# Re-staggering the K rotary, high/low split and half-swap steps across the round schedule on the Vector, Scalar and Sync queues

A Trainium2 kernel in raw Bass, reviewed for correctness before it was run.

## The reference

~~~python
import math
import jax, jax.numpy as jnp
from jax import lax
import numpy as np
D_MODEL = 2048
BATCH = 1
SEQ = 512
DEPTH = 1
MIX_WIDTH = D_MODEL
ATTN_WIDTH = MIX_WIDTH // 2
POOL_WIDTH = MIX_WIDTH - ATTN_WIDTH
HEAD_DIM = 64
N_ATTN_HEADS = ATTN_WIDTH // (2 * HEAD_DIM)
ROT_DIM = HEAD_DIM // 4
ROPE_THETA = 500000.0
POOL_WINDOWS = (2, 4, 8, 16)
N_POOL_GROUPS = len(POOL_WINDOWS)
POOL_GROUP = POOL_WIDTH // N_POOL_GROUPS
IN_WIDTH = 4 * ATTN_WIDTH + 2 * POOL_WIDTH
Q_BLOCK = 128
EPS = 1e-6
kernel_name = 'hybrid_diffattn_pool_block'
def lambda_init(layer_idx):
    return 0.8 - 0.6 * math.exp(-0.3 * (layer_idx - 1))
def rms_norm(x, w):
    xf = x.astype(jnp.float32)
    y = xf * lax.rsqrt(jnp.mean(xf * xf, axis=-1, keepdims=True) + EPS)
    return (y * w.astype(jnp.float32)).astype(x.dtype)
def rope_partial(t, cos, sin):
    half = ROT_DIM // 2
    tf = t.astype(jnp.float32)
    t1 = tf[..., :half]
    t2 = tf[..., half:ROT_DIM]
    out = jnp.concatenate([t1 * cos - t2 * sin, t2 * cos + t1 * sin, tf[..., ROT_DIM:]], axis=-1)
    return out.astype(t.dtype)
def diff_attention(q, k, v, q_norm_w, k_norm_w, lq1, lk1, lq2, lk2, subln_w, lam_init):
    B, S, _ = q.shape
    H, d = N_ATTN_HEADS, HEAD_DIM
    q = rms_norm(q.reshape(B, S, H, 2, d), q_norm_w)
    k = rms_norm(k.reshape(B, S, H, 2, d), k_norm_w)
    pos = jnp.arange(S, dtype=jnp.float32)
    inv_freq = ROPE_THETA ** (-jnp.arange(0, ROT_DIM, 2, dtype=jnp.float32) / ROT_DIM)
    ang = pos[:, None] * inv_freq[None, :]
    cos = jnp.cos(ang)[None, :, None, None, :]
    sin = jnp.sin(ang)[None, :, None, None, :]
    q = rope_partial(q, cos, sin)
    k = rope_partial(k, cos, sin)
    vh = v.reshape(B, S, H, 2 * d).transpose(0, 2, 1, 3)
    kt = k.transpose(0, 2, 3, 1, 4)
    nb = S // Q_BLOCK
    qb = q.reshape(B, nb, Q_BLOCK, H, 2, d).transpose(1, 0, 3, 4, 2, 5)
    f32 = jnp.float32
    lam = (jnp.exp(jnp.sum(lq1.astype(f32) * lk1.astype(f32)))
           - jnp.exp(jnp.sum(lq2.astype(f32) * lk2.astype(f32))) + lam_init)
    scale = 1.0 / math.sqrt(d)
    def block(qblk):
        s = jnp.einsum('bhcqd,bhckd->bhcqk', qblk, kt).astype(f32) * scale
        p = jax.nn.softmax(s, axis=-1)
        a = p[:, :, 0] - lam * p[:, :, 1]
        return jnp.einsum('bhqk,bhke->bhqe', a.astype(vh.dtype), vh)
    o = lax.map(block, qb)
    o = o.transpose(1, 0, 3, 2, 4).reshape(B, S, H, 2 * d)
    o = rms_norm(o, subln_w) * (1.0 - lam_init)
    return o.reshape(B, S, ATTN_WIDTH)
def centred_mean(u, w):
    B, S, C = u.shape
    lo = w // 2
    hi = w - 1 - lo
    up = jnp.pad(u.astype(jnp.float32), ((0, 0), (lo + 1, hi), (0, 0)))
    c = lax.cumsum(up, axis=1)
    total = c[:, w:w + S] - c[:, :S]
    pos = jnp.arange(S)
    cnt = (jnp.minimum(pos + hi, S - 1) - jnp.maximum(pos - lo, 0) + 1).astype(jnp.float32)
    return total / cnt[None, :, None]
def multiscale_pool(u, w_pool, pool_scale):
    B, S, _ = u.shape
    ug = u.reshape(B, S, N_POOL_GROUPS, POOL_GROUP)
    diffs = [centred_mean(ug[:, :, g], w) - ug[:, :, g].astype(jnp.float32)
             for g, w in enumerate(POOL_WINDOWS)]
    dg = jnp.stack(diffs, axis=2).astype(u.dtype)
    y = jnp.einsum('bsgc,gcd->bsgd', dg, w_pool).reshape(B, S, POOL_WIDTH)
    return y * pool_scale
def setup_inputs(seed: int = 0) -> dict:
    key = jax.random.key(seed)
    ks = jax.random.split(key, 14)
    nrm = jax.random.normal
    f32 = jnp.float32
    x = nrm(ks[0], (BATCH, SEQ, D_MODEL), f32)
    norm_w = 1.0 + 0.02 * nrm(ks[1], (DEPTH, D_MODEL), f32)
    w_in = nrm(ks[2], (DEPTH, D_MODEL, IN_WIDTH), f32) * D_MODEL ** -0.5
    q_norm_w = 1.0 + 0.02 * nrm(ks[3], (DEPTH, HEAD_DIM), f32)
    k_norm_w = 1.0 + 0.02 * nrm(ks[4], (DEPTH, HEAD_DIM), f32)
    lambda_q1 = 0.1 * nrm(ks[5], (DEPTH, HEAD_DIM), f32)
    lambda_k1 = 0.1 * nrm(ks[6], (DEPTH, HEAD_DIM), f32)
    lambda_q2 = 0.1 * nrm(ks[7], (DEPTH, HEAD_DIM), f32)
    lambda_k2 = 0.1 * nrm(ks[8], (DEPTH, HEAD_DIM), f32)
    subln_w = 1.0 + 0.02 * nrm(ks[9], (DEPTH, 2 * HEAD_DIM), f32)
    w_pool = nrm(ks[10], (DEPTH, N_POOL_GROUPS, POOL_GROUP, POOL_GROUP), f32) * POOL_GROUP ** -0.5
    pool_scale = 1.0 + 0.02 * nrm(ks[11], (DEPTH, POOL_WIDTH), f32)
    w_out = nrm(ks[12], (DEPTH, MIX_WIDTH, D_MODEL), f32) * MIX_WIDTH ** -0.5
    return {'x': x, 'norm_w': norm_w, 'w_in': w_in, 'q_norm_w': q_norm_w, 'k_norm_w': k_norm_w,
            'lambda_q1': lambda_q1, 'lambda_k1': lambda_k1, 'lambda_q2': lambda_q2, 'lambda_k2': lambda_k2,
            'subln_w': subln_w, 'w_pool': w_pool, 'pool_scale': pool_scale, 'w_out': w_out}
def reference(x, norm_w, w_in, q_norm_w, k_norm_w, lambda_q1, lambda_k1, lambda_q2, lambda_k2,
              subln_w, w_pool, pool_scale, w_out):
    A, P = ATTN_WIDTH, POOL_WIDTH
    for l in range(DEPTH):
        h = rms_norm(x, norm_w[l])
        proj = h @ w_in[l]
        q, k, v, g_a, u_p, g_p = jnp.split(proj, [A, 2 * A, 3 * A, 4 * A, 4 * A + P], axis=-1)
        attn = diff_attention(q, k, v, q_norm_w[l], k_norm_w[l], lambda_q1[l], lambda_k1[l],
                              lambda_q2[l], lambda_k2[l], subln_w[l], lambda_init(l + 1))
        pool = multiscale_pool(u_p, w_pool[l], pool_scale[l])
        mixed = jnp.concatenate([attn * jax.nn.silu(g_a), pool * jax.nn.silu(g_p)], axis=-1)
        x = x + mixed @ w_out[l]
    return x
_drawn_inputs = setup_inputs
def setup_inputs(seed=0):
    import zlib
    import numpy as np
    out = dict(_drawn_inputs(seed))
    spreads = {}
    factors = {'norm_w': 3.41,
     'q_norm_w': 7.305,
     'k_norm_w': 8.0,
     'lambda_q1': 8.0,
     'lambda_q2': 3.2,
     'lambda_k2': 4.922,
     'subln_w': 8.0,
     'pool_scale': 8.0}
    for name, (base, spread) in spreads.items():
        noise = np.random.default_rng([zlib.crc32(name.encode()), seed]).standard_normal(out[name].shape)
        drawn = base * np.exp(spread * noise) if base else spread * noise
        out[name] = __import__('jax').numpy.asarray(drawn.astype(out[name].dtype))
    for name, factor in factors.items():
        out[name] = (out[name] * factor).astype(out[name].dtype)
    return out
~~~

## The kernel before

This version passed the check below.

Parts that the change does not touch are left out, as marked.

~~~python
import math
from contextlib import ExitStack
import concourse.bass as bass
from concourse import mybir
F32 = mybir.dt.float32
F32R = mybir.dt.float32r
ALU = mybir.AluOpType
ACT = mybir.ActivationFunctionType
AX_X = mybir.AxisListType.X
P = 128
HEAD_DIM = 64
N_WINDOWS = 4
EPS = 1e-6
LAMBDA_INIT = 0.2
PAD = 8
RAW_SLOTS = 4
W_SLOTS = 4
def hybrid_block(nc, x, norm_w, w_in, q_norm_w, k_norm_w, lq1, lk1, lq2, lk2, subln_w, w_pool,
                 pool_scale, w_out, identity, pair_ones, rope_cos, rope_sin, inv_count, out):
    SEQ, D = x.shape
    KT = D // P
    ST = SEQ // P
    A = w_in.shape[1] // 6
    GC = 256
    ROUNDS = A // GC
    UNITS, HALVES = 24, 48
    G_UNITS, G_HALVES = 4, 8
    IN_HALVES = ROUNDS * HALVES
    NC = 512
    CHUNKS = D // NC
    C_UNITS, C_HALVES = KT // 2, KT
    START = 1
    CREDIT = ST + START
    ITEMS = 2 * ST
    SCALE = 1.0 / math.sqrt(HEAD_DIM)
    XW = SEQ + 2 * PAD
    K, Q, V, GA, U, GP = range(6)
    COLUMNS = (A, 0, 2 * A, 3 * A, 4 * A, 5 * A)
    with ExitStack() as ctx:
        def sb(name, shape, dt=F32):
            return ctx.enter_context(nc.sbuf_tensor(name, shape, dt))
        def sem(name):
            return ctx.enter_context(nc.semaphore(name))
# ... lines 44 to 89 left out
        row_inv = sb("row_inv", [P, 2])
        coef = sb("coef", [P, 1])
        ps = ctx.enter_context(nc.psum_tensor("ps", [P, 8, 512], F32))
        S0, TB, OB = 4, 6, 7
        OUT_BANKS = ((0, 1, TB, OB), (2, 3, S0, S0 + 1))
        x_rows = mixed[:, :].rearrange("p (t n) -> p t n", t=ST)
        norm_row = work[:, 0:D]
        norm_source = work[0:1, D:2 * D]
        def wk(i):
            return work[:, i * 2 * XW:(i + 1) * 2 * XW].rearrange("p (c n) -> p c n", c=2)[:, :, PAD:PAD + SEQ]
        def wk_cols(i, a, b):
            return work[:, i * 2 * XW:(i + 1) * 2 * XW].rearrange("p (c n) -> p c n", c=2)[:, :, a:b]
        def twice(t):
            return t[:, :].unsqueeze(1).to_broadcast([P, 2, SEQ])
        const_in = sem("const_in")
        lam_loaded = sem("lam_loaded")
        norm_row_in = sem("norm_row_in")
        x_in = [sem(f"x_in{i}") for i in range(ST)]
        norm_spread, rstd_squared = sem("norm_spread"), sem("rstd_squared")
        ident_in, q_moved, k_moved = sem("ident_in"), sem("q_moved"), sem("k_moved")
        q_low_ready, squares_low_ready = sem("q_low_ready"), sem("squares_low_ready")
        x_squared, x_rms_ready, x_normed = sem("x_squared"), sem("x_rms_ready"), sem("x_normed")
        x_transposed, h_hi_ready, h_lo_ready = sem("x_transposed"), sem("h_hi_ready"), sem("h_lo_ready")
        setup_step, lam_summed, lam_exped = sem("setup_step"), sem("lam_summed"), sem("lam_exped")
        raw_in = [sem(f"raw_in{i}") for i in range(RAW_SLOTS)]
        w_hi_ready, w_lo_ready, w_used = sem("w_hi_ready"), sem("w_lo_ready"), sem("w_used")
        wp_in, inv_in, scale_in = sem("wp_in"), sem("inv_in"), sem("scale_in")
        squares_ready, squares_summed, log_ready, rstd_ready = (
            sem("squares_ready"), sem("squares_summed"), sem("log_ready"), sem("rstd_ready"))
        qk_normed, dve_step = sem("qk_normed"), sem("dve_step")
        qk_rotated, qk_hi_ready, k_low_ready = sem("qk_rotated"), sem("qk_hi_ready"), sem("k_low_ready")
        evacuated = sem("evacuated")
        v_transposed, v_hi_ready, v_lo_ready = sem("v_transposed"), sem("v_hi_ready"), sem("v_lo_ready")
        scored, max_ready, exp_done, attn_ready = sem("scored"), sem("max_ready"), sem("exp_done"), sem("attn_ready")
        at_transposed, at_hi_ready, at_lo_ready = sem("at_transposed"), sem("at_hi_ready"), sem("at_lo_ready")
        head_done, head_normed, head_mixed = sem("head_done"), sem("head_normed"), sem("head_mixed")
        wp_hi_ready, wp_lo_ready = sem("wp_hi_ready"), sem("wp_lo_ready")
        diff_ready, diff_hi_ready, diff_lo_ready = sem("diff_ready"), sem("diff_hi_ready"), sem("diff_lo_ready")
        pool_done, pool_mixed = sem("pool_done"), sem("pool_mixed")
        m_hi_ready, m_lo_ready = sem("m_hi_ready"), sem("m_lo_ready")
        res_in = [sem(f"res_in{i}") for i in range(CHUNKS)]
        out_tile_done, out_added, out_stored = sem("out_tile_done"), sem("out_added"), sem("out_stored")
        w_in_rows = w_in.rearrange("(k p) n -> p k n", p=P)
        w_out_rows = w_out.rearrange("(k p) n -> p k n", p=P)
        x_tiles = x.rearrange("(t p) n -> p t n", p=P)
        out_tiles = out.rearrange("(t p) n -> p t n", p=P)
        block = ctx.enter_context(nc.Block())
        @block.sync
        def _(sp):
            for t in range(ST):
                sp.dma_start(x_rows[:, t, :], x_tiles[:, t, :]).then_inc(x_in[t], 16)
            def load_in(unit, rnd):
                g, j = divmod(unit, G_UNITS)
                sp.dma_start(raw[:, unit % RAW_SLOTS, :].rearrange("p (k n) -> p k n", k=4),
                             w_in_rows[:, 4 * j:4 * j + 4, bass.ds(rnd * GC + COLUMNS[g], GC)]
                             ).then_inc(raw_in[unit % RAW_SLOTS], 16)
            def load_out(j, chunk):
                sp.dma_start(raw[:, j % RAW_SLOTS, :].rearrange("p (k n) -> p k n", k=2),
                             w_out_rows[:, 2 * j:2 * j + 2, bass.ds(chunk * NC, NC)]
                             ).then_inc(raw_in[j % RAW_SLOTS], 16)
            for unit in range(RAW_SLOTS):
                load_in(unit, 0)
            for dst, src in ((ones_pair[:, :], pair_ones), (cos_t[:, :], rope_cos),
                             (sin_t[:, :], rope_sin), (sw[:, :], subln_w),
                             (qw[0:64, :], q_norm_w), (qw[64:128, :], q_norm_w),
                             (kw[0:64, :], k_norm_w), (kw[64:128, :], k_norm_w)):
                sp.dma_start(dst, src).then_inc(const_in, 16)
            for n, src in enumerate((lq1, lq2, lk1, lk2)):
                sp.dma_start(lam_in[:, n, :], src.to_broadcast([P, HEAD_DIM])).then_inc(lam_loaded, 16)
            def swap_halves(unit, rnd):
                if unit == 11:
                    sp.wait_ge(q_low_ready, rnd * 2 + 2)
                    sp.dma_start(q_stack[64:128, 0].bitcast(F32), q_low[0:64].bitcast(F32)).then_inc(q_moved, 16)
                    sp.dma_start(q_stack[0:64, 1].bitcast(F32), q_low[64:128].bitcast(F32)).then_inc(q_moved, 16)
                if unit == 9:
                    sp.wait_ge(qk_hi_ready, rnd * 4 + 2)
                    sp.dma_start(kh_twice[64:128, 0].bitcast(F32), kh_twice[0:64, 0].bitcast(F32)).then_inc(k_moved, 16)
                    sp.dma_start(kh_twice[0:64, 1].bitcast(F32), kh_twice[64:128, 1].bitcast(F32)).then_inc(k_moved, 16)
                    sp.wait_ge(k_low_ready, rnd * 2 + 2)
                    sp.dma_start(kl_twice[64:128, 0].bitcast(F32), kl_twice[0:64, 0].bitcast(F32)).then_inc(k_moved, 16)
                    sp.dma_start(kl_twice[0:64, 1].bitcast(F32), kl_twice[64:128, 1].bitcast(F32)).then_inc(k_moved, 16)
            with sp.Fori(0, ROUNDS - 1) as r:
                for unit in range(UNITS):
                    sp.wait_ge(w_lo_ready, r * HALVES + 2 * unit + 2)
                    nxt = unit + RAW_SLOTS
                    if nxt < UNITS:
                        load_in(nxt, r)
                    else:
                        load_in(nxt - UNITS, r + 1)
                    swap_halves(unit, r)
            r = ROUNDS - 1
            for unit in range(UNITS):
                sp.wait_ge(w_lo_ready, r * HALVES + 2 * unit + 2)
                nxt = unit + RAW_SLOTS
                if nxt < UNITS:
                    load_in(nxt, r)
                else:
                    load_out(nxt - UNITS, 0)
                swap_halves(unit, r)
            for j in range(C_UNITS):
                sp.wait_ge(w_lo_ready, IN_HALVES + 2 * j + 2)
                nxt = j + RAW_SLOTS
                load_out(nxt % C_UNITS, nxt // C_UNITS)
                if j % 2 == 1:
                    c = j // 2
                    sp.wait_ge(m_lo_ready, ST * (c + 1))
                    sp.dma_start(x_rows_of(mixed, c, ST, SEQ), x_tiles[:, :, c * NC:(c + 1) * NC]
                                 ).then_inc(res_in[c], 16)
            with sp.Fori(1, CHUNKS - 1) as c:
                for j in range(C_UNITS):
                    sp.wait_ge(w_lo_ready, c * C_HALVES + IN_HALVES + 2 * j + 2)
                    nxt = j + RAW_SLOTS
                    if nxt < C_UNITS:
                        load_out(nxt, c)
                    else:
                        load_out(nxt - C_UNITS, c + 1)
                    if j == 3:
                        sp.wait_ge(out_added, c * ST + CREDIT)
                        sp.dma_start(out_tiles[:, :, bass.ds((c - 1) * NC, NC)],
                                     mixed[:, bass.ds((c - 1) * (ST * SEQ), ST * SEQ)].rearrange(
                                         "p (t n) -> p t n", t=ST)).then_inc(out_stored, 16)
            c = CHUNKS - 1
            for j in range(C_UNITS - RAW_SLOTS):
                sp.wait_ge(w_lo_ready, c * C_HALVES + IN_HALVES + 2 * j + 2)
                load_out(j + RAW_SLOTS, c)
            sp.wait_ge(out_added, c * ST + CREDIT)
            sp.dma_start(out_tiles[:, :, (c - 1) * NC:c * NC],
                         x_rows_of(mixed, c - 1, ST, SEQ)).then_inc(out_stored, 16)
            for t in range(ST):
                sp.wait_ge(out_added, c * ST + CREDIT + t + 1)
                sp.dma_start(out_tiles[:, t, c * NC:(c + 1) * NC],
                             x_rows_of(mixed, c, ST, SEQ)[:, t, :]).then_inc(out_stored, 16)
            sp.wait_ge(out_stored, 16 * (CHUNKS - 1 + ST))
        @block.gpsimd
        def _(pool):
            pool.wait_ge(norm_row_in, 16)
            nc.gpsimd.partition_broadcast(norm_row, norm_source, P).then_inc(norm_spread, 1)
        @block.tensor
        def _(pe):
            for t in range(ST):
                pe.wait_ge(x_normed, t + 1)
                if t == 0:
                    pe.wait_ge(ident_in, 16)
                for b in range(2):
                    if t >= 2:
                        pe.wait_ge(h_lo_ready, 2 * (t - 2) + b + 1)
                    bank = 4 * (t % 2) + 2 * b
                    for i in range(8):
                        last = nc.tensor.transpose(ps[:, bank + i // 4, (i % 4) * P:(i % 4 + 1) * P],
# ... lines 239 to 381 left out
        def _(act):
            act.dma_start(norm_source, norm_w).then_inc(norm_row_in, 16)
            act.dma_start(ident[:, :], identity).then_inc(ident_in, 16)
            nc.scalar.preload_act_table(ACT.Sqrt)
            for started in (evacuated, rstd_ready):
                act.sem_inc(started, START)
            act.wait_ge(setup_step, 1)
            def x_high(t, b):
                act.wait_ge(x_transposed, 2 * t + b + 1)
                bank = 4 * (t % 2) + 2 * b
                nc.scalar.copy(h_hi[:, 8 * b:8 * b + 8, t * P:(t + 1) * P],
                               ps[:, bank:bank + 2, :].rearrange("p b (k s) -> p (b k) s", s=P)
                               ).then_inc(h_hi_ready, 1)
            def x_stats(t):
                act.wait_ge(x_in[t], 16)
                nc.scalar.activation(at_hi[:, :, :].rearrange("p t n -> p (t n)"), x_rows[:, t, :], ACT.Square,
                                     accum_out=x_ss[:, t:t + 1]).then_inc(x_squared, 1)
                act.wait_ge(x_squared, t + 1)
                nc.scalar.activation(x_rms[:, t:t + 1], x_ss[:, t:t + 1], ACT.Sqrt, bias=eps_t[:, :],
                                     scale=1.0 / D).then_inc(x_rms_ready, 1)
            def split_high(h, rnd, base=0, rounds=HALVES):
                unit, part = divmod(h, 2)
                if part == 0:
                    act.wait_ge(raw_in[unit % RAW_SLOTS],
                                (rnd * (rounds // 2 // RAW_SLOTS) + (base // 2 + unit) // RAW_SLOTS + 1) * 16)
                if h >= W_SLOTS or base:
                    act.wait_ge(w_used, rnd * rounds + base + h - W_SLOTS + 1)
                nc.scalar.copy(w_hi[:, h % W_SLOTS, :], raw[:, unit % RAW_SLOTS, part * 512:part * 512 + 512]
                               ).then_inc(w_hi_ready, 1)
            x_stats(0)
            x_stats(1)
            for t in range(ST):
                x_high(t, 0)
                if t + 2 < ST:
                    x_stats(t + 2)
                x_high(t, 1)
                if t == ST - 2:
                    split_high(0, 0)
                    split_high(1, 0)
            for h in range(2, W_SLOTS):
                split_high(h, 0)
            act.wait_ge(lam_summed, 1)
            nc.scalar.activation(lam_exp[:, :], lam_sum[:, :], ACT.Exp).then_inc(lam_exped, 1)
            def rstd(dst, src, width, count):
                act.wait_ge(squares_summed, count)
                nc.scalar.activation(dst, src, ACT.Ln, bias=eps_t[:, :], scale=1.0 / width).then_inc(log_ready, 1)
                act.wait_ge(log_ready, count)
                nc.scalar.activation(dst, dst, ACT.Exp, scale=-0.5).then_inc(rstd_ready, 1)
            def squares(full, high, src):
                nc.scalar.activation(full, src, ACT.Square).then_inc(squares_ready, 1)
                nc.scalar.activation(high, src, ACT.Square).then_inc(squares_ready, 1)
            def mixed_high(k):
                act.wait_ge(w_used, IN_HALVES - G_HALVES + k // 2 + 1)
                if k < 8:
                    act.wait_ge(head_mixed, k + 1 + START)
                else:
                    act.wait_ge(pool_mixed, k - 7 + START)
                nc.scalar.copy(h_hi[:, k, :], mixed[:, k * SEQ:(k + 1) * SEQ]).then_inc(m_hi_ready, 1)
            def act_round(r, last_round=False):
                for m in range(1, HALVES + 1):
                    if m in (8, 16):
                        n = m // 8 - 1
                        if n == 0:
                            nc.scalar.preload_act_table_set(LN_EXP)
                        act.wait_ge(w_used, r * HALVES + m)
                        if n == 0:
                            act.wait_ge(pool_mixed, r * 2 + START)
                        squares(wk(3 * n), sq_hi, ps[:, 2 * n:2 * n + 2, :])
                    if m in (10, 18):
                        n = int(m == 18)
                        rstd(wk(3 * n), ps[:, S0:S0 + 2, :], HEAD_DIM, r * 4 + n + 1)
                        if n == 0:
                            act.wait_ge(rstd_ready, r * 4 + 1 + START)
                            nc.scalar.activation(wk(1), wk(0), ACT.Square).then_inc(rstd_squared, 1)
                    if m in (15, 22):
                        n = int(m == 22)
                        act.wait_ge(qk_rotated, r * 2 + n + 1)
                        for c in range(2):
                            rows = slice(64 * c, 64 * c + 64)
                            nc.scalar.copy((kh_twice, q_stack)[n][rows, c], wk(0)[rows]).then_inc(qk_hi_ready, 1)
                    split_high(m + 3, r)
                    if m == 4:
                        act.wait_ge(wp_lo_ready, r + START)
                        act.wait_ge(pool_mixed, r * 2 + START)
                        act.dma_start(wp_raw[:, :].rearrange("p (k n) -> p k n", k=2),
                                      w_pool[:, bass.ds(r * 2, 2), :]).then_inc(wp_in, 16)
                        act.dma_start(inv_cnt[:, :], inv_count[bass.ds(r, 1), :].to_broadcast([P, SEQ])
                                      ).then_inc(inv_in, 16)
                        act.dma_start(p_scale[:, :], pool_scale[:, bass.ds(r * 2, 2)]).then_inc(scale_in, 16)
                    if m == 24:
                        act.wait_ge(w_used, r * HALVES + 24)
                        act.wait_ge(diff_lo_ready, r + START)
                        nc.scalar.copy(wk(4), ps[:, 0:2, :]).then_inc(evacuated, 1)
                    if m == 26:
                        act.wait_ge(q_moved, r * 32 + 32)
                        for h in range(2):
                            act.wait_ge(v_transposed, r * 2 + h + 1)
                            nc.scalar.copy(v_hi[:, h, :], ps[:, TB + h, :]).then_inc(v_hi_ready, 1)
                    if m == 33:
                        nc.scalar.preload_act_table(ACT.Silu)
                        act.wait_ge(w_used, r * HALVES + 32)
                        act.wait_ge(head_mixed, r * 2 + START)
                        nc.scalar.activation(gate[:, :, :], ps[:, 2:4, :], ACT.Silu).then_inc(evacuated, 1)
                        nc.scalar.preload_act_table_set(LN_EXP)
                    i, odd = divmod(m - 26, 2)
                    if 0 <= i <= ITEMS and not odd:
                        if i >= 1:
                            act.wait_ge(at_transposed, r * ITEMS + i)
                            if i - 1 == ST:
                                act.wait_ge(head_done, r * 2 + 1)
                            t = (i - 1) % ST
                            nc.scalar.copy(at_hi[:, :, t * P:(t + 1) * P],
                                           ps[:, TB, :].rearrange("p (t s) -> p t s", t=ST)
                                           ).then_inc(at_hi_ready, 1)
                        if i < ITEMS:
                            act.wait_ge(max_ready, r * ITEMS + i + 1)
                            for c in range(2):
                                nc.scalar.activation(probs[:, c, :], ps[:, S0 + c, :], ACT.Exp,
                                                     bias=neg_max[:, c:c + 1], scale=SCALE,
                                                     accum_out=row_sum[:, c:c + 1]).then_inc(exp_done, 1)
                    if m in (39, 44):
                        h = int(m == 44)
                        act.wait_ge(head_done, r * 2 + h + 1)
                        act.wait_ge(head_mixed, r * 2 + h + START)
                        act.wait_ge(scored, r * ITEMS + ITEMS)
                        squares(head_out[:, :], hsq_hi, ps[:, OB, :])
                    if m == 41:
                        act.wait_ge(wp_in, r * 16 + 16)
                        nc.scalar.copy(wp_hi, wp_raw[:, :]).then_inc(wp_hi_ready, 1)
                    if m == 40:
                        act.wait_ge(w_used, r * HALVES + 40)
                        act.wait_ge(q_low_ready, r * 2 + 2)
                        nc.scalar.copy(wk(0), ps[:, 0:2, :]).then_inc(evacuated, 1)
                    if m == 42:
                        rstd(head_out[:, :], ps[:, S0, :], 2 * HEAD_DIM, r * 4 + 3)
                    if m == 46:
                        act.wait_ge(diff_ready, r + 1)
                        nc.scalar.copy(diff_hi, wk(4)).then_inc(diff_hi_ready, 1)
                        rstd(head_out[:, :], ps[:, TB, :], 2 * HEAD_DIM, r * 4 + 4)
                        nc.scalar.preload_act_table(ACT.Silu)
                    if m == 48:
                        act.wait_ge(w_used, r * HALVES + HALVES)
                        nc.scalar.activation(wk(0), ps[:, 2:4, :], ACT.Silu).then_inc(evacuated, 1)
                    if last_round and 44 <= m < 48:
                        mixed_high(m - 44)
            with act.Fori(0, ROUNDS - 1) as r:
                act_round(r)
            act_round(ROUNDS - 1, last_round=True)
            for h in range(W_SLOTS, CHUNKS * C_HALVES):
# ... lines 531 to 534 left out
        def _(dve):
# ... lines 536 to 548 left out
                                        ps[:, bank:bank + 2, :].rearrange("p b (k s) -> p (b k) s", s=P),
                                        h_hi[:, 8 * b:8 * b + 8, t * P:(t + 1) * P].bitcast(F32), ALU.subtract
                                        ).then_inc(h_lo_ready, 1)
            dve.wait_ge(norm_spread, 1)
            def x_norm(t):
                dve.wait_ge(x_rms_ready, t + 1)
                setup(nc.vector.reciprocal(x_rstd[:, t:t + 1], x_rms[:, t:t + 1]))
                nc.vector.scalar_tensor_tensor(out=x_rows[:, t, :], in0=x_rows[:, t, :], scalar=x_rstd[:, t:t + 1],
                                               in1=norm_row, op0=ALU.mult, op1=ALU.mult).then_inc(x_normed, 1)
            def split_low(h, rnd, base=0, rounds=HALVES):
                unit, part = divmod(h, 2)
                dve.wait_ge(w_hi_ready, rnd * rounds + base + h + 1)
                nc.vector.tensor_tensor(w_lo[:, h % W_SLOTS, :],
                                        raw[:, unit % RAW_SLOTS, part * 512:part * 512 + 512],
                                        w_hi[:, h % W_SLOTS, :].bitcast(F32), ALU.subtract).then_inc(w_lo_ready, 1)
            x_norm(0)
            x_norm(1)
            for t in range(ST):
                x_low(t, 0)
                if t + 2 < ST:
                    x_norm(t + 2)
                if t == ST - 1:
                    split_low(0, 0)
                x_low(t, 1)
            for h in range(1, W_SLOTS):
                split_low(h, 0)
            dve.wait_ge(x_normed, ST)
            setup(nc.vector.memset(wk_cols(0, 0, PAD), 0.0))
            setup(nc.vector.memset(wk_cols(0, PAD + SEQ, XW), 0.0))
            dve.wait_ge(lam_loaded, 64)
            setup(nc.vector.tensor_tensor(lam_prod[:, :, :], lam_in[:, 0:2, :], lam_in[:, 2:4, :], ALU.mult))
            nc.vector.reduce_sum(lam_sum[:, :], lam_prod[:, :, :], AX_X).then_inc(lam_summed, 1)
            dve.wait_ge(const_in, CONSTS * 16)
            setup(nc.vector.tensor_scalar(sw[:, :], sw[:, :], 1.0 - LAMBDA_INIT, None, ALU.mult))
            setup(nc.vector.tensor_copy(ones_pair_r[:, :], ones_pair[:, :]))
            setup(nc.vector.memset(ones_all_r[:, :].bitcast(F32), 1.0))
            dve.wait_ge(lam_exped, 1)
            setup(nc.vector.tensor_tensor(neg_lam[:, :], lam_exp[:, 1:2], lam_exp[:, 0:1], ALU.subtract))
            setup(nc.vector.tensor_scalar(neg_lam[:, :], neg_lam[:, :], LAMBDA_INIT, None, ALU.subtract))
            def mixed_low(k):
                dve.wait_ge(m_hi_ready, k + 1)
                nc.vector.tensor_tensor(h_lo[:, k, :], mixed[:, k * SEQ:(k + 1) * SEQ],
                                        h_hi[:, k, :].bitcast(F32), ALU.subtract).then_inc(m_lo_ready, 1)
            def dve_round(r, last_round=False):
                step = [0]
                def chain(ins):
                    step[0] += 1
                    ins.then_inc(dve_step, 1)
                    dve.wait_ge(dve_step, r * STEPS + step[0])
                for m in range(1, HALVES + 1):
                    if m in (9, 17):
                        n = (m - 9) // 8
                        dve.wait_ge(squares_ready, r * 8 + 2 * n + 2)
                        nc.vector.tensor_tensor(sq_lo, wk(3 * n), sq_hi.bitcast(F32), ALU.subtract
                                                ).then_inc(squares_low_ready, 1)
                    if m == 11:
                        dve.wait_ge(rstd_squared, r + 1)
                        chain(nc.vector.scalar_tensor_tensor(
                            out=wk(1), in0=ps[:, S0:S0 + 2, :], scalar=HEAD_DIM * EPS, in1=wk(1),
                            op0=ALU.add, op1=ALU.mult))
                        chain(nc.vector.tensor_scalar(wk(1), wk(1), -0.5 / HEAD_DIM, 1.5, ALU.mult, ALU.add))
                    if m in (12, 19):
                        n = int(m == 19)
                        if n == 0:
                            chain(nc.vector.tensor_tensor(wk(0), wk(0), wk(1), ALU.mult))
                        else:
                            dve.wait_ge(rstd_ready, r * 4 + 2 + START)
                        nc.vector.scalar_tensor_tensor(out=wk(0), in0=ps[:, 2 * n:2 * n + 2, :],
                                                       scalar=(kw, qw)[n][:, :], in1=wk(3 * n),
                                                       op0=ALU.mult, op1=ALU.mult).then_inc(qk_normed, 1)
                        dve.wait_ge(qk_normed, r * 2 + n + 1)
                    if m in (13, 19):
                        nc.vector.tensor_tensor(wk(2), wk(0), twice(cos_t), ALU.mult)
                        chain(nc.vector.stream_shuffle(wk(1), wk(0), ROPE_PARTNER))
                    if m in (14, 20):
                        chain(nc.vector.tensor_tensor(wk(1), wk(1), twice(sin_t), ALU.mult))
                    if m in (14, 21):
                        nc.vector.tensor_tensor(wk(0), wk(2), wk(1), ALU.add).then_inc(qk_rotated, 1)
                    if m in (16, 22):
                        n = int(m == 22)
                        for c in range(2):
                            rows = slice(64 * c, 64 * c + 64)
                            dve.wait_ge(qk_hi_ready, r * 4 + 2 * n + c + 1)
                            nc.vector.tensor_tensor(q_low[rows] if n else kl_twice[rows, c], wk(0)[rows],
                                                    (kh_twice, q_stack)[n][rows, c].bitcast(F32), ALU.subtract
                                                    ).then_inc((k_low_ready, q_low_ready)[n], 1)
                    i, odd = divmod(m - 25, 2)
                    if 1 <= i <= ITEMS and not odd:
                        dve.wait_ge(exp_done, r * (2 * ITEMS) + 2 * i)
                        chain(nc.vector.reciprocal(row_inv[:, :], row_sum[:, :]))
                        nc.vector.tensor_tensor(coef[:, :], row_inv[:, 1:2], neg_lam[:, :], ALU.mult)
                        chain(nc.vector.tensor_scalar(probs[:, 0, :], probs[:, 0, :], row_inv[:, 0:1], None,
                                                      ALU.mult))
                        nc.vector.scalar_tensor_tensor(out=probs[:, 0, :], in0=probs[:, 1, :],
                                                       scalar=coef[:, :], in1=probs[:, 0, :],
                                                       op0=ALU.mult, op1=ALU.add).then_inc(attn_ready, 1)
                    split_low(m + 3, r)
                    if m in (40, 45):
                        h = int(m == 45)
                        dve.wait_ge(squares_ready, r * 8 + 2 * h + 6)
                        nc.vector.tensor_tensor(hsq_lo, head_out[:, :], hsq_hi.bitcast(F32), ALU.subtract
                                                ).then_inc(squares_low_ready, 1)
                    if 0 <= i < ITEMS and not odd:
                        dve.wait_ge(scored, r * ITEMS + i + 1)
                        chain(nc.vector.reduce_max(row_max[:, :], ps[:, S0:S0 + 2, :], AX_X))
                        nc.vector.tensor_scalar(neg_max[:, :], row_max[:, :], -SCALE, None, ALU.mult
                                                ).then_inc(max_ready, 1)
                    if odd and 1 <= i <= ITEMS:
                        dve.wait_ge(at_hi_ready, r * ITEMS + i)
                        t = (i - 1) % ST
                        nc.vector.tensor_tensor(at_lo[:, :, t * P:(t + 1) * P],
                                                ps[:, TB, :].rearrange("p (t s) -> p t s", t=ST),
                                                at_hi[:, :, t * P:(t + 1) * P].bitcast(F32), ALU.subtract
                                                ).then_inc(at_lo_ready, 1)
                    if m == 26:
                        for h in range(2):
                            dve.wait_ge(v_hi_ready, r * 2 + h + 1)
                            nc.vector.tensor_tensor(v_lo[:, h, :], ps[:, TB + h, :], v_hi[:, h, :].bitcast(F32),
                                                    ALU.subtract).then_inc(v_lo_ready, 1)
                    if m == 42:
                        dve.wait_ge(wp_hi_ready, r + 1)
                        nc.vector.tensor_tensor(wp_lo, wp_raw[:, :], wp_hi.bitcast(F32),
                                                ALU.subtract).then_inc(wp_lo_ready, 1)
                    if m == 41:
                        dve.wait_ge(evacuated, r * 4 + 3 + START)
                        chain(nc.vector.tensor_tensor(wk_cols(1, 1, 527), wk_cols(0, 0, 526), wk_cols(0, 1, 527),
                                                      ALU.add))
                    if m in (43, 47):
                        h = int(m == 47)
                        dve.wait_ge(rstd_ready, r * 4 + 3 + h + START)
                        nc.vector.scalar_tensor_tensor(out=head_out[:, :], in0=ps[:, OB, :], scalar=sw[:, :],
                                                       in1=head_out[:, :], op0=ALU.mult, op1=ALU.mult
                                                       ).then_inc(head_normed, 1)
                        dve.wait_ge(head_normed, r * 2 + h + 1 + START)
                        nc.vector.tensor_tensor(mixed[:, bass.ds(r * (2 * SEQ) + h * SEQ, SEQ)], head_out[:, :],
                                                gate[:, h, :], ALU.mult).then_inc(head_mixed, 1)
                    if m == 43:
                        chain(nc.vector.tensor_tensor(wk_cols(2, 2, 526), wk_cols(1, 1, 525), wk_cols(1, 3, 527),
                                                      ALU.add))
                        chain(nc.vector.tensor_tensor(wk_cols(3, 4, 524), wk_cols(2, 2, 522), wk_cols(2, 6, 526),
                                                      ALU.add))
                    if m == 44:
                        chain(nc.vector.tensor_tensor(wk(4), wk_cols(3, 4, 516), wk_cols(3, 12, 524), ALU.add))
                    if m == 45:
                        dve.wait_ge(inv_in, r * 16 + 16)
                        chosen = work[:, bass.ds(r * (2 * XW) + 2 * XW, 2 * XW)].rearrange(
                            "p (c n) -> p c n", c=2)[:, :, PAD:PAD + SEQ]
                        chain(nc.vector.tensor_tensor(wk(4), chosen, twice(inv_cnt), ALU.mult))
                        nc.vector.tensor_tensor(wk(4), wk(4), wk(0), ALU.subtract).then_inc(diff_ready, 1)
                    if m == 46:
                        dve.wait_ge(diff_hi_ready, r + 1)
                        nc.vector.tensor_tensor(diff_lo, wk(4), diff_hi.bitcast(F32), ALU.subtract
                                                ).then_inc(diff_lo_ready, 1)
# ... lines 702 to 733 left out
CONSTS = 8
LN_EXP = "natural_log_exp_and_others"
STEPS = 36
ROPE_PARTNER = list(range(8, 16)) + list(range(0, 8)) + list(range(16, 32))
def x_rows_of(mixed, chunk, tiles, width):
    return mixed[:, chunk * tiles * width:(chunk + 1) * tiles * width].rearrange("p (t n) -> p t n", t=tiles)
def kernel(x, norm_w, w_in, q_norm_w, k_norm_w, lambda_q1, lambda_k1, lambda_q2, lambda_k2, subln_w,
# ... lines 741 to 772 left out
    args = [nc.dram_tensor(f"in_{n}", a.shape, mybir.dt.from_np(a.dtype), kind="ExternalInput").ap()
            for n, a in arrays.items()]
    out = nc.dram_tensor("out", (seq, d), F32, kind="ExternalOutput").ap()
# ... lines 776 to 779 left out
~~~

## The change

The change spreads the K branch of the rotary embedding over more half-steps of each projection round, so that its Vector and Scalar work no longer bunches up around steps 14 to 16 beside the weight splits. The sine product moves to step 15, the final add to 16, the high copy to 17 and the low remainder to 18. The partition-swapping DMAs for K follow one weight unit later, at unit 10. The Q branch, all semaphore targets and all arithmetic stay as they were.

~~~diff
--- before.py
+++ after.py
@@ -160,9 +160,9 @@
                 if unit == 11:
                     sp.wait_ge(q_low_ready, rnd * 2 + 2)
                     sp.dma_start(q_stack[64:128, 0].bitcast(F32), q_low[0:64].bitcast(F32)).then_inc(q_moved, 16)
                     sp.dma_start(q_stack[0:64, 1].bitcast(F32), q_low[64:128].bitcast(F32)).then_inc(q_moved, 16)
-                if unit == 9:
+                if unit == 10:
                     sp.wait_ge(qk_hi_ready, rnd * 4 + 2)
                     sp.dma_start(kh_twice[64:128, 0].bitcast(F32), kh_twice[0:64, 0].bitcast(F32)).then_inc(k_moved, 16)
                     sp.dma_start(kh_twice[0:64, 1].bitcast(F32), kh_twice[64:128, 1].bitcast(F32)).then_inc(k_moved, 16)
                     sp.wait_ge(k_low_ready, rnd * 2 + 2)
@@ -452,9 +452,9 @@
                         rstd(wk(3 * n), ps[:, S0:S0 + 2, :], HEAD_DIM, r * 4 + n + 1)
                         if n == 0:
                             act.wait_ge(rstd_ready, r * 4 + 1 + START)
                             nc.scalar.activation(wk(1), wk(0), ACT.Square).then_inc(rstd_squared, 1)
-                    if m in (15, 22):
+                    if m in (17, 22):
                         n = int(m == 22)
                         act.wait_ge(qk_rotated, r * 2 + n + 1)
                         for c in range(2):
                             rows = slice(64 * c, 64 * c + 64)
@@ -619,13 +619,13 @@
                         dve.wait_ge(qk_normed, r * 2 + n + 1)
                     if m in (13, 19):
                         nc.vector.tensor_tensor(wk(2), wk(0), twice(cos_t), ALU.mult)
                         chain(nc.vector.stream_shuffle(wk(1), wk(0), ROPE_PARTNER))
-                    if m in (14, 20):
+                    if m in (15, 20):
                         chain(nc.vector.tensor_tensor(wk(1), wk(1), twice(sin_t), ALU.mult))
-                    if m in (14, 21):
+                    if m in (16, 21):
                         nc.vector.tensor_tensor(wk(0), wk(2), wk(1), ALU.add).then_inc(qk_rotated, 1)
-                    if m in (16, 22):
+                    if m in (18, 22):
                         n = int(m == 22)
                         for c in range(2):
                             rows = slice(64 * c, 64 * c + 64)
                             dve.wait_ge(qk_hi_ready, r * 4 + 2 * n + c + 1)
~~~

## The check

The check is the build for the chip, then a run in the instruction-level simulator with its race detector on. The run must end, and the outputs must be finite and agree with the reference within bounds. The ways it can end:

A. it passes
B. a data race: two accesses to the same memory (SBUF, PSUM or DRAM) that nothing orders, a PSUM bank conflict among them
C. a semaphore race: a wait that different increments can meet, or an increment or clear that is not ordered with a wait and can change what the wait sees
D. deadlock or hang: instructions wait on each other for ever, whether the build finds the cycle, the simulator stops, or the run times out
E. NaN or inf turns up in an output or on the way
F. wrong values: finite, but they differ from the reference by more than the check allows
G. a read of memory that was never written or still holds another tile's data, or an access out of bounds
H. the build refuses the kernel: no space, an operand or instruction that the hardware rules do not allow, or a check of the builder such as low-precision accumulation
I. the chip stops the program with an error

## The review, before the run

**Step sets.** The K steps become cos and shuffle 13, sine 15, add 16, high copy 17, low 18. Q keeps 19, 20, 21, 22, 22. `n = int(m == 22)` still selects K for 17 and 18, and no K step shares an index with a Q step. Each tuple still fires twice per round, so per-round counts are unchanged: `qk_rotated` 2, `qk_hi_ready` 4, `k_low_ready` 2, `k_moved` 64. The number of `chain` calls is also unchanged, so the `STEPS` base holds over all four rounds.

**Deadlock.**
- ACT at 17 waits `qk_rotated >= 2r+1`. DVE issues that add at the top of 16, after `split_low(18)`, which needs only ACT's step 15.
- DVE at 17 needs ACT's `squares` at 16. DVE at 18 needs the two copies at ACT 17, which precede `split_high(20)`.
- ACT's `rstd` at 18 needs the PE sum, fed by `sq_lo` from DVE 17.
- No cycle appears among these.
- SP unit 10 waits for 22 low halves. Half 21 is split at DVE 18, after the low remainders, so the `k_low_ready` wait is already met.
- The K DMAs still precede Q's DMAs at unit 11. The first score, which DVE awaits at 25, cannot be starved by them.

**wk(0).**
- DVE writes it at 16. ACT reads it at 17 after `qk_rotated`. DVE reads it at 18 after `qk_hi_ready`, which closes the read-after-write through ACT.
- The next writer is the Q `scalar_tensor_tensor` at 19. ACT's reads are ordered before it, because DVE waited for both `qk_hi_ready` increments at 18.
- DVE's own low remainders at 18 also read wk(0). The old code had them at 16, before `sq_lo` at 17. The wait on `rstd_ready` at 19 therefore covered them, through `squares_low_ready` and the PE sum.
- Now they come after `sq_lo`, and no semaphore wait at 19 covers them. Only the order of the Vector queue, with `split_low(21)` in between, protects this write-after-read.
- The Trainium skill's VectorE page, "VectorE: DVE Perf Modes", reports a same-engine read-after-write as stale. It also says the next operation does not start until the pipeline has emptied, so the later write should not overtake the earlier read.
- A strict race detector could still object. The setup code's `dve.wait_ge(x_normed, ST)` before the memsets over `norm_row` suggests some caution about this class of hazard.

**wk(1) and wk(2).** They now stay live until the add at DVE 16. Sine waits for the shuffle's `chain`, and the add waits for sine's `chain`. The Q writes at 19 follow `qk_rotated`, the ACT copies and `qk_hi_ready`. ACT's Q squares at 16 no longer follow the K rotation, but they write wk(3) and `sq_hi`. This would matter only if `sq_hi` lay over wk(1) or wk(2), and its definition is not shown. It feeds float32r matmuls, so a float32r scratch tensor is the likelier home.

**kh_twice and kl_twice.** Both are written later than before, so the previous round's readers are further away. The DMAs still wait `qk_hi_ready >= 4r+2` and `k_low_ready >= 2r+2`. In the old order the Q squares at 16 and `sq_lo` at 17 already followed the K copies, so `sq_hi` and `sq_lo` cannot share storage with them.

**PSUM.** K's banks 0 and 1 are released by the normalisation at step 12, which did not move. Q's banks 2 and 3 and the sum banks keep their readers. No moved instruction touches PSUM.

**Raw weight slots.** `load_in(14)` is now issued before the K swap rather than after it. Its guard and its semaphore counts are the same.

**Shapes and numerics.** Operands, partition halves and bitcasts are identical, and values are computed in the same order. No new uninitialised read appears.

**Least trusted place:** the low remainder at 18 followed by the Q overwrite of wk(0) at 19, which rests on in-order execution of one engine. The unseen aliases and the PE code come next.

Chances: A 0.60, B 0.28, C 0.02, D 0.04, E 0.01, F 0.03, G 0.01, H 0.01, I 0.00.

Forecast: A

## The result

The version failed with a data race.

~~~text
RaceCondition: Single-core race (core 0)
WRITE(work) without proper synchronization with prior op READ(work) which is DVE instruction #58, but this WRITE is only synchronized with DVE instructions through #56.
Prior Instruction I-3219 : DVE TensorTensor wait:S[qk_hi_ready]>=R[DVE_tmp_3216] out=[dt.float32r@kl_twice_set:[[2048, 64], [1, 1024]]] in=[dt.float32@work_set+8:[[5280, 64], [528, 2], [1, 512]], dt.float32@kh_twice_set:[[2048, 64], [1, 1024]]] op=AluOpType.subtract  update:S[k_low_ready]++1
Current Instruction I-3231 : DVE TensorScalarPtr wait:S[rstd_ready]>=R[DVE_tmp_3228] out=[dt.float32@work_set+8:[[5280, 128], [528, 2], [1, 512]]] in=[dt.float32@ps_set+1024:[[4096, 128], [1, 1024]], dt.float32@qw_set:[[1, 128], [1, 1]], dt.float32@work_set+3176:[[5280, 128], [528, 2], [1, 512]]] op0=AluOpType.mult reverse0=False op1=AluOpType.mult reverse1=False apply_transpose=False is_tensor_scalar_addr=False is_scalar_tensor_tensor=True is_tensor_tensor_scan=False negate_second_output=False  update:S[qk_normed]++1
~~~

## The repair

A later version passed the same check. Against the failing version:

~~~diff
--- before.py
+++ after.py
@@ -606,18 +606,19 @@
                         chain(nc.vector.scalar_tensor_tensor(
                             out=wk(1), in0=ps[:, S0:S0 + 2, :], scalar=HEAD_DIM * EPS, in1=wk(1),
                             op0=ALU.add, op1=ALU.mult))
                         chain(nc.vector.tensor_scalar(wk(1), wk(1), -0.5 / HEAD_DIM, 1.5, ALU.mult, ALU.add))
                     if m in (12, 19):
                         n = int(m == 19)
                         if n == 0:
                             chain(nc.vector.tensor_tensor(wk(0), wk(0), wk(1), ALU.mult))
                         else:
+                            dve.wait_ge(k_low_ready, r * 2 + 2)
                             dve.wait_ge(rstd_ready, r * 4 + 2 + START)
                         nc.vector.scalar_tensor_tensor(out=wk(0), in0=ps[:, 2 * n:2 * n + 2, :],
                                                        scalar=(kw, qw)[n][:, :], in1=wk(3 * n),
                                                        op0=ALU.mult, op1=ALU.mult).then_inc(qk_normed, 1)
                         dve.wait_ge(qk_normed, r * 2 + n + 1)
                     if m in (13, 19):
                         nc.vector.tensor_tensor(wk(2), wk(0), twice(cos_t), ALU.mult)
                         chain(nc.vector.stream_shuffle(wk(1), wk(0), ROPE_PARTNER))
                     if m in (15, 20):
~~~

## Why

**What collided.** The tool's write is the Q branch's `scalar_tensor_tensor` at step 19. It reads 1024 elements from `ps_set+1024` (PSUM banks 2 and 3), `qw_set` and `work_set+3176`. With `XW` = 512 + 16 = 528, `wk(3)` starts at 3 × 1056 + 8 = 3176, and the output `work_set+8` is `wk(0)`. The prior read is a K low remainder that reads `wk(0)` on 64 partitions and writes `kl_twice`. Neither `kl_twice_set` nor `work_set+8` carries a partition offset, so it is the `c == 0` instruction.

**Why nothing ordered them.** Both run on the Vector engine. The write's only wait is `dve.wait_ge(rstd_ready, r * 4 + 2 + START)`. ACT raises `rstd_ready` after `act.wait_ge(squares_summed, count)`. That sum takes `sq_lo`, which DVE makes at the top of step 17. The wait therefore proves that DVE has finished through `sq_lo`, and no later instruction. The PE half of this path is in omitted code and is inferred.

**The numbers agree.** In DVE code order, `sq_lo` at 17 is followed by `split_low(20)` at 17, and then by the first low remainder at 18. If `sq_lo` is #56, those are #57 and #58. The tool says "only synchronized with DVE instructions through #56" and names the read #58. The second remainder, at the next position, is uncovered for the same reason, although the tool stopped at the first.

`split_low(21)`, which lies between, adds no cover. Its `w_hi_ready` comes from an ACT copy whose own wait is `w_used` for half 17, a half that DVE had split at step 14.

**What changed.** The deciding line is `if m in (18, 22)`, formerly `(16, 22)`. At 16 the remainders preceded `sq_lo`, so the step-19 wait covered them without naming them. Moving them past `sq_lo` dropped that cover. Step 17 would not have kept it either, because the `sq_lo` block stands above the remainder block in the loop body.

The sine, add, high-copy and `unit == 10` changes do not create this pair. The final add at 16 still precedes `sq_lo`, so the later reuse of `wk(1)` and `wk(2)` stays covered.

**The repair.** It adds one line, `dve.wait_ge(k_low_ready, r * 2 + 2)`, before the Q write. `k_low_ready` rises twice per round, once per remainder, so 2r + 2 is reached only when both remainders of round r have completed. Both increments come from earlier instructions on the same queue, so the wait cannot deadlock.

This is a cure, not a silenced check: it puts a real completion edge between both reads and the overwrite. The repair has no unrelated lines. The later version passed, so no other fault of the re-staggering shows in this check.

**Not settled.** The register-held wait targets, such as `R[DVE_tmp_3228]`, point to the rolled loop rather than the unrolled last round. The message does not name the trip, nor does it show whether any value would have been wrong.

## On a chip

Probably only the checker objects, but no chip run is shown. The Trainium skill's "VectorE: DVE Perf Modes" page says that the next Vector operation normally waits for the pipeline to empty, and by the code the second remainder and `split_low(21)` also stand between the read and the overwrite. The same page warns that operations which are not held start earlier. By its model of held instructions, the second remainder (start partition 64 after 0) and `split_low(21)` (0 after 64) are both held, so each starts after every earlier Vector instruction has finished. Its measured stale-data failures are reads after writes, not a write after a read.

## The review in hindsight

The review found the exact pair and the exact cause: "Now they come after `sq_lo`, and no semaphore wait at 19 covers them." It named this the least trusted place and still chose A, giving B 0.28.

The step that went wrong was to close the gap with hardware order: "the later write should not overtake the earlier read." That speaks to a chip, while the check was a simulator with its race detector on. Choosing A leaned, without evidence, on the detector accepting Vector queue order as synchronisation, although the review had said that a strict detector could object.

The code pointed the other way. `dve.wait_ge(x_normed, ST)` makes DVE wait for its own `x_norm` reads of `norm_row` before its own memsets overwrite part of that region. That is the same kind of hazard, a write after a read on one engine, guarded by a semaphore. The review cited this line and gave it too little weight. Having shown that the old cover came through `squares_low_ready` and was now gone, it had enough to forecast B.

## What to carry to other kernels

When an instruction moves later in a hand-synchronised schedule, list the waits that used to cover it indirectly and check that each one still follows from that instruction or from a later one on its engine. A wait that comes back through another engine proves completion only up to the instruction that fed that path. In this run the race detector did not accept program order on one engine for a write after a read. Before a buffer is reused, check that a wait or an explicit drain ahead of the overwrite covers the completion of every reader; where the readers are compute instructions of one engine, the last reader's own semaphore is the direct way to say so.
